# A change to a kernel

A Trainium2 kernel in Tile for eight cores. Each change is traced through the code before it is run; then its result is given, and at the end why.

## The inputs

From the reference program:

~~~python
D_MODEL = 1024
BATCH = 1
SEQ = 1024
DEPTH = 1
ATTN_WIDTH = D_MODEL // 2
ATTN_HEAD_DIM = 64
ATTN_QK_DIM = ATTN_HEAD_DIM // 2
ATTN_HEADS = ATTN_WIDTH // ATTN_HEAD_DIM
POOL_WIDTH = D_MODEL // 4
POOL_WINDOWS = (2, 4, 8, 16)
POOL_GROUPS = len(POOL_WINDOWS)
POOL_GROUP_DIM = POOL_WIDTH // POOL_GROUPS
CONV_WIDTH = D_MODEL // 4
CONV_GROUPS = 4
CONV_K = 3
MIX_WIDTH = ATTN_WIDTH + POOL_WIDTH + CONV_WIDTH
IN_WIDTH = 3 * ATTN_WIDTH + POOL_WIDTH + 3 * CONV_WIDTH
D_FF = ((8 * D_MODEL // 3 + 255) // 256) * 256
Q_BLOCK = 128
EPS = 1e-6
kernel_name = "hymba_style_diffattn_pool_shortconv_encoder"
_drawn_inputs = setup_float32
def setup_float32(seed: int = 0) -> dict:
    key = jax.random.key(0)
    ks = jax.random.split(key, 20)
    f32 = jnp.float32
    n = lambda k, shape, s: jax.random.normal(k, shape, f32) * s
    return {
        "x": n(ks[0], (BATCH, SEQ, D_MODEL), 1.0),
        "c": n(ks[1], (BATCH, D_MODEL), 1.0),
        "w_ada": n(ks[2], (DEPTH, D_MODEL, 6 * D_MODEL), D_MODEL ** -0.5),
        "b_ada": n(ks[3], (DEPTH, 6 * D_MODEL), 0.02),
        "g_mix": 1.0 + n(ks[4], (DEPTH, D_MODEL), 0.1),
        "w_in": n(ks[5], (DEPTH, D_MODEL, IN_WIDTH), D_MODEL ** -0.5),
        "lambda_q1": n(ks[6], (DEPTH, ATTN_QK_DIM), 0.1),
        "lambda_k1": n(ks[7], (DEPTH, ATTN_QK_DIM), 0.1),
        "lambda_q2": n(ks[8], (DEPTH, ATTN_QK_DIM), 0.1),
        "lambda_k2": n(ks[9], (DEPTH, ATTN_QK_DIM), 0.1),
        "g_subln": 1.0 + n(ks[10], (DEPTH, ATTN_WIDTH), 0.1),
        "w_pool": n(ks[11], (DEPTH, POOL_GROUPS, POOL_GROUP_DIM, POOL_GROUP_DIM), POOL_GROUP_DIM ** -0.5),
        "pool_scale": 1.0 + n(ks[12], (DEPTH, POOL_WIDTH), 0.1),
        "conv_w": n(ks[13], (DEPTH, CONV_K, CONV_WIDTH), 0.5),
        "w_out": n(ks[14], (DEPTH, MIX_WIDTH, D_MODEL), MIX_WIDTH ** -0.5),
        "g_ffn": 1.0 + n(ks[15], (DEPTH, D_MODEL), 0.1),
        "w_gate_up": n(ks[16], (DEPTH, D_MODEL, 2 * D_FF), D_MODEL ** -0.5),
        "w_down": n(ks[17], (DEPTH, D_FF, D_MODEL), D_FF ** -0.5),
        "g_final": 1.0 + n(ks[18], (D_MODEL,), 0.1),
    }
def setup_float32(seed=0):
    import zlib
    import numpy as np
    out = dict(_drawn_inputs(seed))
    spreads = {}
    factors = {'lambda_q1': 8.0, 'lambda_k1': 8.0, 'lambda_q2': 6.15, 'lambda_k2': 8.0}
    for name, (base, spread) in spreads.items():
        noise = np.random.default_rng([zlib.crc32(name.encode()), seed]).standard_normal(out[name].shape)
        drawn = base * np.exp(spread * noise) if base else spread * noise
        out[name] = __import__('jax').numpy.asarray(drawn.astype(out[name].dtype))
    for name, factor in factors.items():
        out[name] = (out[name] * factor).astype(out[name].dtype)
    return out
def setup_inputs():
    return {k: jnp.asarray(v).astype(jnp.bfloat16) for k, v in setup_float32(0).items()}
~~~

## The kernel

This version passes the check below.

~~~python
import contextlib
import numpy as np
import ml_dtypes
from concourse import bass, mybir
BF = mybir.dt.bfloat16
F32 = mybir.dt.float32
AF = mybir.ActivationFunctionType
ALU = mybir.AluOpType
AX = mybir.AxisListType
ds = bass.ds
EPS = 1e-6
LAMBDA_INIT = 0.2
QSCALE = 32 ** -0.5
GROUPS = [list(range(8))]
A8 = ("core_a", "core_b", "hbm")
def input_shard_spec():
    return {
        "x": (None, A8, None),
        "c": (None, A8),
        "w_ada": (None, A8, None),
        "g_subln": (None, A8),
    }
def _tables():
    bf = ml_dtypes.bfloat16
    pos = np.arange(1024)
    blk, r = (pos // 128) * 128.0, (pos % 128) * 1.0
    one = np.ones(1024)
    aug = np.zeros((8, 5, 3, 1024))
    ct = np.zeros((8, 128, 2, 128))
    edge = np.zeros((8, 128, 258))
    sel = np.zeros((128, 2, 128))
    for p in range(128):
        for h in range(2):
            sel[p, h, (p % 64) + 64 * h] = 1.0
    for h in range(8):
        s = 2.0 ** (-(h + 1))
        aug[h, :, 0] = [0 * one, -s * blk, -s * r, one, one]
        aug[h, :, 1] = [one, one, one, s * blk, s * r]
        aug[h, :, 2] = [one, -one, -one, -s * blk, -s * r]
        k = np.arange(128)[:, None]
        q = np.arange(128)[None, :]
        ck = -2.0 * s * np.maximum(0, k - q)
        for p in range(128):
            for hh in range(2):
                ct[h, p, hh] = ck[(p % 64) + 64 * hh]
        edge[h, :, 0] = float(h > 0)
        edge[h, :, 1] = float(h < 7)
        t = h * 128 + np.arange(128)
        for g, w in enumerate((2, 4, 8, 16)):
            lo = np.clip(t - w // 2, 0, 1024)
            hi = np.clip(t + w - w // 2, 0, 1024)
            b = 64 * (g % 2)
            edge[h, b:b + 64, 2 + 128 * (g // 2):130 + 128 * (g // 2)] = 1.0 / (hi - lo)
    return dict(
        aug=aug.astype(bf), ct=ct.astype(bf), sel=sel.astype(bf),
        ident=np.eye(128).astype(bf), edge=edge.astype(np.float32),
    )
def kernel(tc, ins, outs):
    with contextlib.ExitStack() as es:
        _body(tc, ins, outs, es)
def _body(tc, ins, outs, es):
    nc = tc.nc
    T = {k: nc.inline_tensor(v, name="tab_" + k) for k, v in _tables().items()}
    x, w_in, w_ada = ins["x"][0], ins["w_in"][0], ins["w_ada"][0]
    w_out, w_gu, w_dn = ins["w_out"][0], ins["w_gate_up"][0], ins["w_down"][0]
    out = outs[0][0]
    PE, ACT, DVE, POOL, SP = nc.tensor, nc.scalar, nc.vector, nc.gpsimd, nc.sync
    SYNC = mybir.DependencyInfo(mybir.DependencyClass.Sync, mybir.DependencyReason.DATA)
    per = es.enter_context(tc.sbuf_pool(name="per", bufs=1))
    wk = es.enter_context(tc.sbuf_pool(name="wk", bufs=2))
    wts = es.enter_context(tc.sbuf_pool(name="wts", bufs=1))
    early = contextlib.ExitStack()
    ea = early.enter_context(tc.sbuf_pool(name="ea", bufs=1))
    mid = es.enter_context(tc.sbuf_pool(name="mid", bufs=1, side="right"))
    wpo = es.enter_context(tc.sbuf_pool(name="wpo", bufs=1, side="right"))
    attn = contextlib.ExitStack()
    at_ = attn.enter_context(tc.sbuf_pool(name="at_", bufs=1, side="right"))
    es.enter_context(tc.manual_schedule())
    ACT.preload_act_table_set("natural_log_exp_and_others")
    wz = per.tile([128, 512], BF, name="wz")
    DVE.memset(wz[:], 0.0)
    xo = per.tile([128, 1024], BF, name="xo")
    SP.dma_start(out=xo[:], in_=x)
    crow = per.tile([1, 128], BF, name="crow")
    SP.dma_start(out=crow[:], in_=ins["c"][:, :])
    ident = per.tile([128, 128], BF, name="ident")
    SP.dma_start(out=ident[:], in_=T["ident"][:, :])
    wa = ea.tile([128, 48, 128], BF, name="wa")
    adav = w_ada.rearrange("p (m c) -> p m c", c=128)
    SP.dma_start(out=wa[:, 0:16, :], in_=adav[:, 0:16, :])
    pid = SP.partition_id()
    pid_g = POOL.partition_id()
    wr = ea.tile([128, 8, 192], BF, name="wr")
    for s in range(3):
        SP.dma_start(out=wr[:, :, s * 64:(s + 1) * 64],
                     in_=w_in[:, ds(pid * 64 + s * 512, 64)].rearrange("(j p) c -> p j c", p=128))
    sm = per.tile([72, 128], BF, name="sm")
    for (o, n, src) in ((0, 48, ins["b_ada"][0]), (48, 8, ins["g_mix"][0]), (56, 8, ins["g_ffn"][0]),
                        (64, 6, ins["conv_w"][0].rearrange("k c -> (k c)")), (70, 2, ins["pool_scale"][0])):
        ACT.dma_start(out=sm[o:o + n, :], in_=src.rearrange("(a p) -> a p", p=128))
    QK = at_.tile([128, 3, 1024], BF, name="QK")
    for p in range(2):
        POOL.memset(QK[64 * p + 32:64 * p + 64], 0.0)
    for p in range(2):
        SP.dma_start(out=QK[64 * p + 32:64 * p + 37], in_=T["aug"][ds(pid, 1)].rearrange("o a b c -> (o a) b c"))
    CT = at_.tile([128, 2, 128], BF, name="CT")
    SP.dma_start(out=CT[:], in_=T["ct"][ds(pid, 1)].rearrange("o a b c -> (o a) b c"))
    SEL = at_.tile([128, 2, 128], BF, name="SEL")
    SP.dma_start(out=SEL[:], in_=T["sel"][:, :, :])
    lv = per.tile([128, 4, 32], BF, name="lv")
    for i, nm in enumerate(("lambda_q1", "lambda_k1", "lambda_q2", "lambda_k2")):
        SP.dma_start(out=lv[:, i, :], in_=ins[nm][0].partition_broadcast(128))
    gb = per.tile([128, 64], BF, name="gb")
    SP.dma_start(out=gb[:], in_=ins["g_subln"][0].partition_broadcast(128))
    edge = mid.tile([128, 258], F32, name="edge")
    SP.dma_start(out=edge[:], in_=T["edge"][ds(pid, 1)].rearrange("o a b -> (o a) b"))
    wbd = mid.tile([128, 2, 128], BF, name="wbd")
    POOL.memset(wbd[:], 0.0)
    for g in range(4):
        b = 64 * (g % 2)
        SP.dma_start(out=wbd[b:b + 64, g // 2, b:b + 64], in_=ins["w_pool"][0, g])
    bulk, issued = [], []
    wpc = wpo.tile([128, 8, 1024], BF, name="wpc", offset=0)
    wo = wpo.tile([128, 8, 1024], BF, name="wo", offset=16384)
    NT = [(i * 512, 512) for i in range(5)] + [(2560, 256)]
    NF = len(NT)
    gsrc = w_gu.rearrange("(j p) c -> p j c", p=128)
    wg, wd = {}, {}
    for h in range(2):
        bulk.append(lambda h=h: SP.dma_start(out=wa[:, 16 + 16 * h:32 + 16 * h, :], in_=adav[:, 16 + 16 * h:32 + 16 * h, :]))
    for h in range(2):
        bulk.append(lambda h=h: SP.dma_start(out=wpc[:, 4 * h:4 * h + 4, :], in_=w_in[512 * h:512 * h + 512, 1536:2560].rearrange("(j p) c -> p j c", p=128)))
    for h in range(2):
        bulk.append(lambda h=h: SP.dma_start(out=wo[:, 4 * h:4 * h + 4, :], in_=w_out[512 * h:512 * h + 512, :].rearrange("(j p) c -> p j c", p=128)))
    def q_gu(pool, i):
        def go(b, h):
            o, n = NT[i]
            if i not in wg:
                wg[i] = pool().tile([128, 2, 8, n], BF, name=f"wg{i}")
            return SP.dma_start(out=wg[i][:, b, 4 * h:4 * h + 4], in_=gsrc[:, 4 * h:4 * h + 4, 2816 * b + o:2816 * b + o + n])
        for b in range(2):
            for h in range(2):
                bulk.append(lambda b=b, h=h: go(b, h))
    def q_dn(i):
        def go(h):
            o, n = NT[i]
            nj = n // 128
            if i not in wd:
                wd[i] = (pools["late1"].tile([128, nj, 1024], BF, name=f"wd{i}") if i < 4 else
                         wpo.tile([128, nj, 1024], BF, name=f"wd{i}", offset=20480 + 8192 * (i - 4)))
            s = slice(h * nj // 2, (h + 1) * nj // 2)
            return SP.dma_start(out=wd[i][:, s], in_=w_dn[o + s.start * 128:o + s.stop * 128, :].rearrange("(j p) c -> p j c", p=128))
        for h in range(2):
            bulk.append(lambda h=h: go(h))
    pools = {}
    for i in range(NF):
        q_gu((lambda: wts) if i < 4 else (lambda: pools["late2"]) if i == 4 else (lambda: pools["late1"]), i)
        if i > 0:
            q_dn(i - 1)
    q_dn(NF - 1)
    gfb = per.tile([128, 1024], BF, name="gfb")
    bulk.append(lambda: SP.dma_start(out=gfb[:], in_=ins["g_final"][:].partition_broadcast(128)))
    def pump(n, after=None):
        for _ in range(min(n, len(bulk))):
            d = bulk.pop(0)()
            if len(issued) >= 3:
                tc.add_manual_dep(d.ins, issued[-3].ins.name, SYNC, reason="pace")
            if after is not None:
                tc.add_manual_dep(d.ins, after.ins.name, SYNC, reason="gate")
                after = None
            issued.append(d)
    eps = per.tile([128, 1], F32, name="eps")
    DVE.memset(eps[:], EPS)
    one11 = per.tile([1, 1], BF, name="one11")
    DVE.memset(one11[:], 1.0)
    vaug = at_.tile([128, 8, 2, 65], BF, name="vaug")
    DVE.memset(vaug[:, :, :, 64:65], 1.0)
    G = ea.tile([128, 2, 10, 512], BF, name="G")
    for e in (0, 9):
        POOL.memset(G[:, :, e, :], 0.0)
    def rsqrt(dst, ss, n, tag):
        ln = wk.tile([128, dst.shape[1]], F32, name="ln", tag="ln" + tag)
        ACT.activation(out=ln[:], in_=ss, func=AF.Ln, bias=eps[:], scale=1.0 / n)
        return ACT.activation(out=dst, in_=ln[:], func=AF.Exp, scale=-0.5)
    xoT = per.tile([128, 8, 128], BF, name="xoT")
    madA = ea.tile([128, 8, 16], F32, name="madA")
    madB = per.tile([128, 8, 32], F32, name="madB")
    mpA = per.tile([128, 16], F32, name="mpA")
    mpB = per.tile([128, 32], F32, name="mpB")
    smT = per.tile([128, 72], F32, name="smT")
    modsA = per.tile([128, 16], F32, name="modsA")
    modsB = per.tile([128, 32], F32, name="modsB")
    A1 = per.tile([128, 8], F32, name="A1")
    A2 = per.tile([128, 8], F32, name="A2")
    sh1b = per.tile([128, 8], BF, name="sh1b")
    ps = es.enter_context(tc.psum_pool(name="ps", bufs=1))
    BK = 2048
    pst = ps.tile([128, 512], F32, name="pst", offset=0)
    tp = ps.tile([128, 8, 128], BF, name="tp", offset=BK)
    smp = ps.tile([128, 72], BF, name="smp", offset=2 * BK)
    pq = [ps.tile([128, 512], F32, name=f"pq{h}", offset=(3 + h) * BK) for h in range(2)]
    pvb = ps.tile([128, 64], F32, name="pvb", offset=5 * BK)
    pv = ps.tile([128, 8, 64], F32, name="pv", offset=6 * BK)
    def warm(pt, n):
        for _ in range(n):
            PE.matmul(pt[:], lhsT=wz[:, 0:128], rhs=wz[:], start=True, stop=True)
    dmy = ps.tile([128, 512], F32, name="dmy", offset=7 * BK)
    PE.matmul(pst[:, 0:1], lhsT=crow[:], rhs=one11[:], start=True, stop=True)
    ce = per.tile([128, 1], F32, name="ce")
    cact = per.tile([128, 1], BF, name="cact")
    ss = per.tile([128, 2], F32, name="ss")
    junk = wk.tile([128, 1024], BF, name="junk", bufs=1)
    ACT.activation(out=junk[:, 0:512], in_=xo[:, 0:512], func=AF.Square, accum_out=ss[:, 0:1])
    DVE.scalar_tensor_tensor(out=junk[:, 512:1024], in0=xo[:, 512:1024], scalar=1.0, in1=xo[:, 512:1024],
                             op0=ALU.mult, op1=ALU.mult, accum_out=ss[:, 1:2])
    sst = per.tile([128, 1], F32, name="sst")
    DVE.tensor_tensor(out=sst[:], in0=ss[:, 0:1], in1=ss[:, 1:2], op=ALU.add)
    rs = per.tile([128, 1], F32, name="rs")
    rsqrt(rs[:], sst[:], 1024, "x")
    ACT.activation(out=ce[:], in_=pst[:, 0:1], func=AF.Exp, scale=-1.0)
    xs = wk.tile([128, 1024], BF, name="xs", bufs=1)
    for h in range(2):
        DVE.tensor_scalar(out=xs[:, h * 512:(h + 1) * 512], in0=xo[:, h * 512:(h + 1) * 512], scalar1=rs[:], scalar2=None, op0=ALU.mult)
    DVE.tensor_scalar(out=ce[:], in0=ce[:], scalar1=1.0, scalar2=None, op0=ALU.add)
    DVE.reciprocal(out=ce[:], in_=ce[:])
    DVE.tensor_tensor(out=cact[:], in0=pst[:, 0:1], in1=ce[:], op=ALU.mult)
    warm(dmy, 8)
    for j in range(8):
        PE.transpose(out=tp[:, j, :], in_=xs[:, j * 128:(j + 1) * 128], identity=ident[:])
    for m in range(16):
        PE.matmul(pst[:, 16 + m:17 + m], lhsT=wa[:, m, :], rhs=cact[:], start=True, stop=True)
    PE.transpose(out=smp[:], in_=sm[:], identity=ident[0:72, 0:72])
    warm(dmy, 10)
    DVE.tensor_copy(out=xoT[:, 0:4, :], in_=tp[:, 0:4, :])
    ACT.copy(out=xoT[:, 4:8, :], in_=tp[:, 4:8, :])
    DVE.tensor_copy(out=mpA[:], in_=pst[:, 16:32])
    ACT.copy(out=smT[:], in_=smp[:])
    with tc.collective(replica_groups=GROUPS, shared_outs=[madA[:], G[:, 0, 1:9, :], G[:, 1, 1:9, :]], sems=3) as cc:
        s0, s1, s2 = cc.sems
        pat = "R p f -> S p R f"
        i0 = cc.remote_dma_broadcast_einops(madA[:], mpA[:], remote_sem=s0, repeat=pat)
        i1 = cc.remote_dma_broadcast_einops(G[:, 0, 1:9, :], xoT[:, 0:4, :].rearrange("p a b -> p (a b)"), remote_sem=s1, repeat=pat)
        i2 = cc.remote_dma_broadcast_einops(G[:, 1, 1:9, :], xoT[:, 4:8, :].rearrange("p a b -> p (a b)"), remote_sem=s2, repeat=pat)
        cc.wait_inc(s0, i0, acquire=[madA[:]])
        cc.wait_inc(s1, i1, acquire=[G[:, 0, 1:9, :]])
        cc.wait_inc(s2, i2, acquire=[G[:, 1, 1:9, :]])
    DVE.tensor_reduce(out=modsA[:], in_=madA[:].rearrange("p r m -> p m r"), axis=AX.X, op=ALU.add)
    DVE.tensor_tensor(out=modsA[:], in0=modsA[:], in1=smT[:, 0:16], op=ALU.add)
    DVE.scalar_tensor_tensor(out=A1[:], in0=modsA[:, 8:16], scalar=1.0, in1=smT[:, 48:56], op0=ALU.add, op1=ALU.mult)
    DVE.tensor_copy(out=sh1b[:], in_=modsA[:, 0:8])
    ws = ea.tile([128, 8, 192], BF, name="ws")
    for j in range(8):
        if j % 5 < 3:
            DVE.tensor_scalar(out=ws[:, j, :], in0=wr[:, j, :], scalar1=A1[:, j:j + 1], scalar2=None, op0=ALU.mult)
        else:
            ACT.activation(out=ws[:, j, :], in_=wr[:, j, :], func=AF.Copy, scale=A1[:, j:j + 1])
    for j in range(8):
        PE.matmul(pst[:, 64:65], lhsT=wr[:, j, 0:128], rhs=sh1b[:, j:j + 1], start=(j == 0), stop=(j == 7))
    for j in range(8):
        PE.matmul(pvb[:], lhsT=sh1b[:, j:j + 1].to_broadcast([128, 128]), rhs=wr[:, j, 128:192], start=(j == 0), stop=(j == 7))
    qkb = per.tile([128, 1], F32, name="qkb")
    qkbs = per.tile([128, 1], F32, name="qkbs")
    vb = per.tile([128, 64], F32, name="vb")
    DVE.tensor_copy(out=qkb[:], in_=pst[:, 64:65])
    DVE.tensor_scalar(out=qkbs[:], in0=qkb[:], scalar1=QSCALE, scalar2=None, op0=ALU.mult)
    DVE.tensor_copy(out=vb[:], in_=pvb[:])
    lp = per.tile([128, 2, 32], F32, name="lp")
    ls = per.tile([128, 2], F32, name="ls")
    neglam = per.tile([128, 1], F32, name="neglam")
    gbs = per.tile([128, 64], F32, name="gbs")
    lv2 = lv[:].rearrange("p (a b) f -> p a b f", b=2)
    DVE.tensor_tensor(out=lp[:], in0=lv2[:, :, 0, :], in1=lv2[:, :, 1, :], op=ALU.mult)
    DVE.tensor_reduce(out=ls[:], in_=lp[:], axis=AX.X, op=ALU.add)
    ACT.activation(out=ls[:], in_=ls[:], func=AF.Exp)
    DVE.scalar_tensor_tensor(out=neglam[:], in0=ls[:, 1:2], scalar=-LAMBDA_INIT, in1=ls[:, 0:1],
                             op0=ALU.add, op1=ALU.subtract)
    DVE.tensor_scalar(out=gbs[:], in0=gb[:], scalar1=1.0 - LAMBDA_INIT, scalar2=None, op0=ALU.mult)
    hown = mid.tile([128, 8, 144], BF, name="hown")
    for j in range(8):
        DVE.tensor_scalar(out=hown[:, j, 8:136], in0=xoT[:, j, :], scalar1=A1[:, j:j + 1], scalar2=modsA[:, j:j + 1],
                          op0=ALU.mult, op1=ALU.add)
    Gv = G[:].rearrange("p a r (j c) -> p a r j c", c=128)
    def qk(j0, j1, h):
        for j in range(j0, j1):
            last = PE.matmul(pq[h][:], lhsT=ws[:, j, 0:128], rhs=Gv[:, j // 4, 1 + 4 * h:5 + 4 * h, j % 4, :],
                             start=(j == 0), stop=(j == 7), skip_group_check=True)
        return last
    qk(0, 4, 1)
    qk(0, 4, 0)
    gate = qk(4, 8, 1)
    qk(4, 8, 0)
    pump(7, after=gate)
    for h in (1, 0):
        sl = slice(h * 512, (h + 1) * 512)
        for p in range(2):
            q0, k0 = 32 * p, 64 + 32 * p
            if h == 1:
                ACT.activation(out=QK[64 * p:64 * p + 32, 1, sl], in_=pq[h][k0:k0 + 32, :], func=AF.Identity,
                               bias=qkb[k0:k0 + 32, :])
                ACT.activation(out=QK[64 * p:64 * p + 32, 0, sl], in_=pq[h][q0:q0 + 32, :], func=AF.Identity,
                               bias=qkbs[q0:q0 + 32, :], scale=QSCALE)
            else:
                DVE.tensor_scalar(out=QK[64 * p:64 * p + 32, 1, sl], in0=pq[h][k0:k0 + 32, :],
                                  scalar1=qkb[k0:k0 + 32, :], scalar2=None, op0=ALU.add)
        for p in range(2):
            q0 = 32 * p
            if h == 0:
                DVE.tensor_scalar(out=QK[64 * p:64 * p + 32, 0, sl], in0=pq[h][q0:q0 + 32, :],
                                  scalar1=QSCALE, scalar2=qkbs[q0:q0 + 32, :], op0=ALU.mult, op1=ALU.add)
            POOL.tensor_copy(out=QK[64 * p:64 * p + 32, 2, sl], in_=QK[64 * p:64 * p + 32, 1, sl])
    def vproj(i0, i1):
        for i in range(i0, i1):
            for j in range(8):
                PE.matmul(pv[:, i, :], lhsT=Gv[:, j // 4, 1 + i, j % 4, :], rhs=ws[:, j, 128:192],
                          start=(j == 0), stop=(j == 7))
    halo = mid.tile([128, 8, 2, 8], BF, name="halo")
    for a in range(2):
        js = slice(4 * a, 4 * a + 4)
        POOL.tensor_copy(out=halo[:, js, 0, :], in_=Gv[:, a, ds(pid_g, 1), :, 120:128].rearrange("p o j c -> p (o j) c"))
        POOL.tensor_copy(out=halo[:, js, 1, :], in_=Gv[:, a, ds(pid_g + 2, 1), :, 0:8].rearrange("p o j c -> p (o j) c"))
    hv = halo[:].rearrange("p j s c -> p j (s c)")
    POOL.tensor_tensor(out=hv, in0=hv, in1=A1[:].unsqueeze(2).to_broadcast([128, 8, 16]), op=ALU.mult)
    POOL.tensor_tensor(out=hv, in0=hv, in1=modsA[:, 0:8].unsqueeze(2).to_broadcast([128, 8, 16]), op=ALU.add)
    for e in range(2):
        POOL.tensor_scalar(out=hown[:, :, 136 * e:136 * e + 8], in0=halo[:, :, e, :], scalar1=edge[:, e:e + 1],
                           scalar2=None, op0=ALU.mult)
    asend = per.tile([128, 8, 64], BF, name="asend")
    arecv = per.tile([128, 8, 64], BF, name="arecv")
    mixT = per.tile([128, 8, 128], BF, name="mixT")
    gt1b = per.tile([128, 1024], BF, name="gt1b")
    gt2b = per.tile([128, 1024], BF, name="gt2b")
    AT = at_.tile([128, 8, 64], F32, name="AT")
    asq = per.tile([128, 8], F32, name="asq")
    ars = per.tile([128, 8], F32, name="ars")
    mT = per.tile([32, 128], BF, name="mT")
    up = mid.tile([128, 2, 144], F32, name="up")
    xc = mid.tile([128, 2, 144], F32, name="xc")
    cc_ = mid.tile([128, 2, 144], F32, name="cc_")
    bg = mid.tile([128, 2, 144], F32, name="bg")
    yc = mid.tile([128, 2, 128], F32, name="yc")
    Stiles = {}
    red = {}
    PT = {}
    def S(t, p, h):
        qt = 7 - t
        if (t, p, h) not in Stiles:
            Stiles[t, p, h] = ps.tile([128, 512], F32, name="S", offset=0, bufs=3)
        s = Stiles[t, p, h]
        r0 = 64 * p
        R = slice(r0, r0 + 64)
        qs = slice(qt * 128, (qt + 1) * 128)
        a, b = h * 512, (h + 1) * 512
        d0, d1 = qt * 128, (qt + 1) * 128
        if a < d0:
            e = min(b, d0)
            PE.matmul(s[:, 0:e - a], lhsT=QK[R, 0, qs], rhs=QK[R, 1, a:e], start=True, stop=True)
        if b > d1:
            z = max(a, d1)
            PE.matmul(s[:, z - a:512], lhsT=QK[R, 0, qs], rhs=QK[R, 2, z:b], start=True, stop=True)
        if a <= d0 < b:
            PE.matmul(s[:, d0 - a:d1 - a], lhsT=QK[R, 0, qs], rhs=QK[R, 1, d0:d1], start=True, stop=False)
            for hh in range(2):
                PE.matmul(s[:, d0 - a:d1 - a], lhsT=CT[r0:r0 + 64, hh, :], rhs=SEL[r0:r0 + 64, hh, :],
                          start=False, stop=(hh == 1))
    def mx(t, p, h):
        if t not in red:
            red[t] = wk.tile([128, 2, 2], F32, name="red")
        DVE.tensor_reduce(out=red[t][:, p, h:h + 1], in_=Stiles.pop((t, p, h))[:], axis=AX.X, op=ALU.max)
    nms = {}
    def nmax(t):
        nms[t] = wk.tile([128, 2], BF, name="nm")
        DVE.tensor_reduce(out=nms[t][:], in_=red.pop(t)[:], axis=AX.X, op=ALU.max, negate=True)
    OB = {}
    def ob():
        if not OB:
            OB[0] = ps.tile([128, 512], F32, name="OB", offset=6 * BK)
        return OB[0]
    def mr(t):
        qt = 7 - t
        for p in range(2):
            r = 64 * p + 32
            PE.matmul(ob()[r:r + 1, 384:512], lhsT=nms[t][:, p:p + 1], rhs=ident[:], start=True, stop=True)
        nms.pop(t)
    def mrc(t):
        qt = 7 - t
        for p in range(2):
            r = 64 * p + 32
            ACT.copy(out=QK[r:r + 1, 0, qt * 128:(qt + 1) * 128], in_=ob()[r:r + 1, 384:512])
    ST = {}
    def st(t, g):
        qt = 7 - t
        for p in range(2):
            ST[t, g, p] = ps.tile([128, 4, 128], F32, name="ST", offset=3 * BK, bufs=3)
        qs = slice(qt * 128, (qt + 1) * 128)
        for ki in range(4):
            kt = 4 * g + ki
            ks = slice(kt * 128, (kt + 1) * 128)
            for p in range(2):
                r0 = 64 * p
                R = slice(r0, r0 + 64)
                PE.matmul(ST[t, g, p][:, ki, :], lhsT=QK[R, 2 if kt > qt else 1, ks], rhs=QK[R, 0, qs],
                          start=True, stop=(kt != qt))
                if kt == qt:
                    for hh in range(2):
                        PE.matmul(ST[t, g, p][:, ki, :], lhsT=SEL[r0:r0 + 64, hh, :], rhs=CT[r0:r0 + 64, hh, :],
                                  start=False, stop=(hh == 1))
    def ex(t, g):
        if t not in PT:
            PT[t] = at_.tile([128, 2, 8, 128], BF, name="PT", bufs=2)
        for p in range(2):
            ACT.activation(out=PT[t][:, p, 4 * g:4 * g + 4, :], in_=ST.pop((t, g, p))[:], func=AF.Exp)
    def pvm(t):
        o = 192 * (t % 2)
        for p in range(2):
            for kt in range(8):
                PE.matmul(ob()[:, o + 65 * p:o + 65 * p + 65], lhsT=PT[t][:, p, kt, :], rhs=vaug[:, kt, p, :],
                          start=(kt == 0), stop=(kt == 7))
        PT.pop(t)
    def comb(t):
        o = 192 * (t % 2)
        O = ob()[:, o:o + 130].rearrange("q (p c) -> q p c", p=2)
        rc = wk.tile([128, 2], F32, name="rc")
        DVE.reciprocal(out=rc[:], in_=O[:, :, 64])
        yield
        tt = wk.tile([128, 64], F32, name="tt")
        DVE.tensor_scalar(out=tt[:], in0=O[:, 0, 0:64], scalar1=rc[:, 0:1], scalar2=None, op0=ALU.mult)
        yield
        DVE.scalar_tensor_tensor(out=AT[:, t, :], in0=O[:, 1, 0:64], scalar=rc[:, 1:2], in1=tt[:], op0=ALU.mult, op1=ALU.add)
        yield
        jk = wk.tile([128, 64], F32, name="jk")
        DVE.scalar_tensor_tensor(out=jk[:], in0=AT[:, t, :], scalar=1.0, in1=AT[:, t, :], op0=ALU.mult, op1=ALU.mult,
                                 accum_out=asq[:, t:t + 1])
        yield
    def subln(t0, t1):
        rsqrt(ars[:, t0:t1], asq[:, t0:t1], 64, "a")
        for t in range(t0, t1):
            DVE.scalar_tensor_tensor(out=asend[:, 7 - t, :], in0=AT[:, t, :], scalar=ars[:, t:t + 1],
                                     in1=gbs[:], op0=ALU.mult, op1=ALU.mult)
    def misc(dt=F32, n=512):
        return ps.tile([128, n], dt, name="misc", offset=7 * BK)
    def f_ada():
        pt = misc()
        for m in range(32):
            PE.matmul(pt[:, m:m + 1], lhsT=wa[:, 16 + m, :], rhs=cact[:], start=True, stop=True)
        yield
        ACT.copy(out=mpB[:], in_=pt[:, 0:32])
        with tc.collective(replica_groups=GROUPS, shared_outs=[madB[:]], sems=1) as cc:
            inc = cc.remote_dma_broadcast_einops(madB[:], mpB[:], remote_sem=cc.sems[0], repeat="R p f -> S p R f")
            cc.wait_inc(cc.sems[0], inc, acquire=[madB[:]])
    def f_mods():
        DVE.tensor_reduce(out=modsB[:], in_=madB[:].rearrange("p r m -> p m r"), axis=AX.X, op=ALU.add)
        DVE.tensor_tensor(out=modsB[:], in0=modsB[:], in1=smT[:, 16:48], op=ALU.add)
        DVE.scalar_tensor_tensor(out=A2[:], in0=modsB[:, 16:24], scalar=1.0, in1=smT[:, 56:64], op0=ALU.add, op1=ALU.mult)
        mb = wk.tile([128, 32], BF, name="mb")
        DVE.tensor_copy(out=mb[:], in_=modsB[:])
        pt = misc(BF, 128)
        PE.transpose(out=pt[0:32, :], in_=mb[:], identity=ident[:])
        yield
        ACT.copy(out=mT[:], in_=pt[0:32, :])
    def f_row(m0, dst, h):
        pt = misc()
        for jj in range(4):
            m = m0 + 4 * h + jj
            PE.matmul(pt[:, jj * 128:(jj + 1) * 128], lhsT=ident[0:32, m:m + 1].to_broadcast([32, 128]), rhs=mT[:],
                      start=True, stop=True)
        yield
        ACT.copy(out=dst[:, h * 512:(h + 1) * 512], in_=pt[:])
    def f_pc(m, dst, then=None):
        pt = misc()
        for j in range(8):
            PE.matmul(pt[:, 0:144], lhsT=wpc[:, j, m * 128:(m + 1) * 128], rhs=hown[:, j, :], start=(j == 0), stop=(j == 7))
        yield
        ACT.copy(out=dst, in_=pt[:, 0:144])
        if then:
            then()
    s2t = mid.tile([128, 2, 143], F32, name="s2t")
    s4t = mid.tile([128, 2, 141], F32, name="s4t")
    s8t = mid.tile([128, 137], F32, name="s8t")
    s16t = mid.tile([128, 129], F32, name="s16t")
    dT = mid.tile([128, 2, 128], BF, name="dT")
    def f_pool():
        POOL.tensor_tensor(out=s2t[:], in0=up[:, :, 0:143], in1=up[:, :, 1:144], op=ALU.add)
        POOL.tensor_tensor(out=s4t[:], in0=s2t[:, :, 0:141], in1=s2t[:, :, 2:143], op=ALU.add)
        POOL.tensor_tensor(out=s8t[:], in0=s4t[:, 1, 0:137], in1=s4t[:, 1, 4:141], op=ALU.add)
        POOL.tensor_tensor(out=s16t[:], in0=s8t[:, 0:129], in1=s8t[:, 8:137], op=ALU.add)
        tot = [s2t[0:64, 0, 7:135], s4t[64:128, 0, 6:134], s8t[0:64, 4:132], s16t[64:128, 0:128]]
        for g in range(4):
            P = slice(64 * (g % 2), 64 * (g % 2) + 64)
            m_ = wk.tile([128, 128], F32, name="m_")
            c0 = 2 + 128 * (g // 2)
            POOL.tensor_tensor(out=m_[P, :], in0=tot[g], in1=edge[P, c0:c0 + 128], op=ALU.mult)
            POOL.tensor_tensor(out=dT[P, g // 2, :], in0=m_[P, :], in1=up[P, g // 2, 8:136], op=ALU.subtract)
    def f_conv(t):
        u = wk.tile([128, 144], F32, name="u")
        POOL.tensor_tensor(out=u[:], in0=cc_[:, t, :], in1=xc[:, t, :], op=ALU.mult)
        tm = wk.tile([128, 128], F32, name="tm")
        POOL.tensor_scalar(out=yc[:, t, :], in0=u[:, 7:135], scalar1=smT[:, 64 + t:65 + t], scalar2=None, op0=ALU.mult)
        for k in (1, 2):
            POOL.tensor_scalar(out=tm[:], in0=u[:, 7 + k:135 + k], scalar1=smT[:, 64 + 2 * k + t:65 + 2 * k + t], scalar2=None, op0=ALU.mult)
            POOL.tensor_tensor(out=yc[:, t, :], in0=yc[:, t, :], in1=tm[:], op=ALU.add)
        POOL.tensor_tensor(out=mixT[:, 6 + t, :], in0=yc[:, t, :], in1=bg[:, t, 8:136], op=ALU.mult)
    def f_wbd():
        pt = misc()
        for t in range(2):
            PE.matmul(pt[:, t * 128:(t + 1) * 128], lhsT=wbd[:, t, :], rhs=dT[:, t, :], start=True, stop=True)
        yield
        for t in range(2):
            ACT.activation(out=mixT[:, 4 + t, :], in_=pt[:, t * 128:(t + 1) * 128], func=AF.Copy, scale=smT[:, 70 + t:71 + t])
    fillB = {0: f_ada(), 1: f_pc(1, up[:, 1, :], f_pool), 2: f_pc(4, cc_[:, 0, :]), 3: f_pc(2, bg[:, 0, :], lambda: f_conv(0)),
             4: f_pc(5, cc_[:, 1, :]), 5: f_row(0, gt1b, 0), 6: f_wbd()}
    fillA = {0: f_pc(0, up[:, 0, :]), 1: f_pc(6, xc[:, 0, :]), 2: f_mods(), 3: f_pc(7, xc[:, 1, :]),
             4: f_pc(3, bg[:, 1, :], lambda: f_conv(1)), 5: f_row(0, gt1b, 1)}
    blocks = ((0, 1), (1, 1), (0, 0), (1, 0))
    for b in blocks[0:2]:
        S(0, *b)
    vproj(0, 4)
    for b in blocks[0:2]:
        mx(0, *b)
    for b in blocks[2:4]:
        S(0, *b)
        mx(0, *b)
    nmax(0)
    vproj(4, 8)
    for b in blocks[0:2]:
        S(1, *b)
    DVE.tensor_tensor(out=vaug[:, :, 0, 0:64], in0=pv[:], in1=vb[:].unsqueeze(1).to_broadcast([128, 8, 64]), op=ALU.add)
    mr(0)
    mrc(0)
    DVE.tensor_scalar(out=vaug[:, :, 1, 0:64], in0=vaug[:, :, 0, 0:64], scalar1=neglam[:], scalar2=None, op0=ALU.mult)
    none = iter(())
    fa = none
    for t in range(8):
        cb = comb(t - 1) if t > 0 else none
        st(t, 0)
        if t < 7:
            S(t + 1, *blocks[2])
            mx(t + 1, *blocks[0])
            mx(t + 1, *blocks[1])
        ex(t, 0)
        for _ in fa:
            pass
        if t > 0:
            pvm(t - 1)
        next(cb, None)
        st(t, 1)
        if t < 7:
            S(t + 1, *blocks[3])
            mx(t + 1, *blocks[2])
            next(cb, None)
            mx(t + 1, *blocks[3])
            next(cb, None)
            nmax(t + 1)
        for _ in cb:
            pass
        ex(t, 1)
        if t == 5:
            subln(0, 4)
        if t == 7:
            subln(4, 7)
        if t < 6:
            S(t + 2, *blocks[0])
        fb = fillB.get(t, none)
        next(fb, None)
        if t < 6:
            S(t + 2, *blocks[1])
        for _ in fb:
            pass
        if t == 1:
            early.close()
            pools["late1"] = es.enter_context(tc.sbuf_pool(name="late1", bufs=1, reuse_waits="tile"))
            pump(9)
        if t < 7:
            mr(t + 1)
            mrc(t + 1)
        fa = fillA.get(t, none)
        next(fa, None)
    pvm(7)
    for _ in comb(7):
        pass
    subln(7, 8)
    for h in range(2):
        for _ in f_row(24, gt2b, h):
            pass
    attn.close()
    pools["late2"] = es.enter_context(tc.sbuf_pool(name="late2", bufs=1, side="right", reuse_waits="tile"))
    with tc.collective(replica_groups=GROUPS, shared_outs=[arecv[:]], sems=1) as cc:
        inc = cc.remote_dma_broadcast_einops(arecv[:], asend[:], remote_sem=cc.sems[0], rearrange="R p S f -> S p R f")
        cc.wait_inc(cc.sems[0], inc, acquire=[arecv[:]])
    h2T = xoT
    x1 = per.tile([128, 1024], F32, name="x1")
    py = [ps.tile([128, 512], F32, name=f"py{h}", offset=h * BK) for h in range(2)]
    pa = ps.tile([128, 4, 128], BF, name="pa", offset=2 * BK)
    for h in range(2):
        for n, j in enumerate((4, 5, 6, 7)):
            PE.matmul(py[h][:], lhsT=mixT[:, j, :], rhs=wo[:, j, h * 512:(h + 1) * 512], start=(n == 0), stop=False,
                      skip_group_check=True)
    warm(ps.tile([128, 512], F32, name="dmy2", offset=4 * BK), 2)
    av = arecv[:].rearrange("p r f -> p (r f)")
    for j in range(4):
        gate = PE.transpose(out=pa[:, j, :], in_=av[:, j * 128:(j + 1) * 128], identity=ident[:])
    pump(100, after=gate)
    DVE.tensor_copy(out=mixT[:, 0:4, :], in_=pa[:])
    s1v = per.tile([128, 4], F32, name="s1v")
    for h in range(2):
        for j in range(4):
            PE.matmul(py[h][:], lhsT=mixT[:, j, :], rhs=wo[:, j, h * 512:(h + 1) * 512], start=False, stop=(j == 3), skip_group_check=True)
    for h in range(2):
        sl = [slice(h * 512 + q * 256, h * 512 + (q + 1) * 256) for q in range(2)]
        for q in range(2):
            DVE.tensor_tensor(out=x1[:, sl[q]], in0=py[h][:, q * 256:(q + 1) * 256], in1=gt1b[:, sl[q]], op=ALU.mult)
        for q in range(2):
            DVE.tensor_tensor(out=x1[:, sl[q]], in0=x1[:, sl[q]], in1=xo[:, sl[q]], op=ALU.add)
            jk2 = wk.tile([128, 1024], BF, name="junk", bufs=1)
            ACT.activation(out=jk2[:, 0:256], in_=x1[:, sl[q]], func=AF.Square, accum_out=s1v[:, 2 * h + q:2 * h + q + 1])
    s1t = per.tile([128, 1], F32, name="s1t")
    r1 = per.tile([128, 1], F32, name="r1")
    DVE.tensor_reduce(out=s1t[:], in_=s1v[:], axis=AX.X, op=ALU.add)
    rsqrt(r1[:], s1t[:], 1024, "1")
    xs = wk.tile([128, 1024], BF, name="xs", bufs=1)
    pa2 = [ps.tile([128, 5, 128], BF, name="pa2a", offset=3 * BK), ps.tile([128, 3, 128], BF, name="pa2b", offset=4 * BK)]
    for h in range(2):
        DVE.tensor_scalar(out=xs[:, h * 512:(h + 1) * 512], in0=x1[:, h * 512:(h + 1) * 512], scalar1=r1[:], scalar2=None, op0=ALU.mult)
    where = {0: (0, 0), 1: (1, 0), 2: (0, 1), 3: (1, 1), 4: (0, 2), 5: (0, 3), 6: (1, 2), 7: (0, 4)}
    for j in range(8):
        b, k = where[j]
        PE.transpose(out=pa2[b][:, k, :], in_=xs[:, j * 128:(j + 1) * 128], identity=ident[:])
    for j in range(8):
        b, k = where[j]
        if b == 0:
            DVE.tensor_scalar(out=h2T[:, j, :], in0=pa2[b][:, k, :], scalar1=A2[:, j:j + 1], scalar2=modsB[:, 8 + j:9 + j],
                              op0=ALU.mult, op1=ALU.add)
        else:
            ACT.activation(out=h2T[:, j, :], in_=pa2[b][:, k, :], func=AF.Identity, scale=A2[:, j:j + 1],
                           bias=modsB[:, 8 + j:9 + j])
    ACT.preload_act_table_set("silu_and_others")
    pgu = [[ps.tile([128, 4, 128], F32, name=f"pgu{b}{i}", offset=(4 + 2 * i + b) * BK) for b in range(2)] for i in range(2)]
    pd = [ps.tile([128, 512], F32, name=f"pd{h}", offset=h * BK) for h in range(2)]
    aT = {}
    def gateup(i):
        o, n = NT[i]
        nj = n // 128
        t = pgu[i % 2]
        for b in range(2):
            for f in range(nj):
                for j in range(8):
                    PE.matmul(t[b][:, f, :], lhsT=wg[i][:, b, j, f * 128:(f + 1) * 128], rhs=h2T[:, j, :],
                              start=(j == 0), stop=(j == 7))
        sg = wk.tile([128, 4, 128], F32, name="sg")
        ACT.activation(out=sg[:, 0:nj], in_=t[0][:, 0:nj], func=AF.Silu)
        aT[i] = wk.tile([128, 4, 128], BF, name="aT")
        DVE.tensor_tensor(out=aT[i][:, 0:nj], in0=t[1][:, 0:nj], in1=sg[:, 0:nj], op=ALU.mult)
    def down(i, h):
        nj = NT[i][1] // 128
        for j in range(nj):
            PE.matmul(pd[h][:], lhsT=aT[i][:, j, :], rhs=wd[i][:, j, h * 512:(h + 1) * 512],
                      start=(i == 0 and j == 0), stop=(i == NF - 1 and j == nj - 1), skip_group_check=True)
    for i in range(NF):
        gateup(i)
        if 0 < i < NF - 1:
            for h in range(2):
                down(i - 1, h)
    ACT.preload_act_table_set("natural_log_exp_and_others")
    x2 = wpo.tile([128, 1024], F32, name="x2", offset=16384)
    s2v = per.tile([128, 2], F32, name="s2v")
    for h in range(2):
        down(NF - 2, h)
        down(NF - 1, h)
        sl = slice(h * 512, (h + 1) * 512)
        DVE.tensor_tensor(out=x2[:, sl], in0=pd[h][:], in1=gt2b[:, sl], op=ALU.mult)
        DVE.tensor_tensor(out=x2[:, sl], in0=x2[:, sl], in1=x1[:, sl], op=ALU.add)
        jk2 = wk.tile([128, 1024], BF, name="junk", bufs=1)
        ACT.activation(out=jk2[:, 0:512], in_=x2[:, sl], func=AF.Square, accum_out=s2v[:, h:h + 1])
    s2s = per.tile([128, 1], F32, name="s2s")
    r2 = per.tile([128, 1], F32, name="r2")
    DVE.tensor_tensor(out=s2s[:], in0=s2v[:, 0:1], in1=s2v[:, 1:2], op=ALU.add)
    rsqrt(r2[:], s2s[:], 1024, "1")
    osb = wk.tile([128, 1024], BF, name="xs", bufs=1)
    for h in range(2):
        sl = slice(h * 512, (h + 1) * 512)
        os_ = osb[:, sl]
        ev = wpo.tile([128, 8, 512], BF, name=f"ev{h}", offset=8192 * h)
        DVE.scalar_tensor_tensor(out=os_, in0=x2[:, sl], scalar=r2[:], in1=gfb[:, sl], op0=ALU.mult, op1=ALU.mult)
        with tc.collective(replica_groups=GROUPS, shared_outs=[ev[:]], sems=1) as cc:
            inc = cc.remote_dma_broadcast_einops(ev[:], os_, remote_sem=cc.sems[0], repeat="R p f -> S p R f")
            cc.wait_inc(cc.sems[0], inc, acquire=[ev[:]])
        SP.dma_start(out=out[:, sl].rearrange("(r p) f -> p r f", p=128), in_=ev[:])
~~~

## The check

Each version is built for the chip and then run in the instruction-level simulator with its race detector on. The run must end, and the outputs must be finite and agree with the reference within bounds. A version can fail by a data race, a semaphore race, a deadlock, NaN or inf, wrong values, a read of memory that it has not written, or a refusal by the build. The simulator fills memory that was never written with NaN and refuses most reads of bytes that still belong to an earlier tile. Tile gives a tile its slot at its first write; tiles of one tag take their slots in the order in which the code first writes them, while other ready work may be reordered; a deadlock over slots is found when the kernel is built. The race detector takes semaphore waits and drains, with what follows from them, as order. Queue order serves between TensorE's matmuls and transposes, except in the row-tile case below; on another engine it does not order a compute instruction's write after an earlier compute instruction's read, whatever the distance. It also counts as data races, when nothing orders them, two engines on one PSUM bank and 32-partition quadrant, reads included; two matmuls from different row tiles of one tiling mode into one bank and quadrant; and two Pool instructions in which different Q7 cores both read or both write the same 16 partitions, the cores being counted from each operand's start partition. A wait on an engine's compute instruction covers its earlier compute instructions. Most reads of SBUF or PSUM bytes last written under another tensor's name are refused, padding included.

## Change 1, to the kernel above

~~~diff
--- before.py
+++ after.py
@@ -90,17 +90,24 @@
     SP.dma_start(out=wa[:, 0:16, :], in_=adav[:, 0:16, :])
     pid = SP.partition_id()
     pid_g = POOL.partition_id()
+    G = ea.tile([128, 2, 10, 512], BF, name="G")
+    Gv = G[:].rearrange("p a r (j c) -> p a r j c", c=128)
+    for a in range(2):
+        POOL.memset(Gv[:, a, 0, :, 120:128], 0.0)
+        POOL.memset(Gv[:, a, 9, :, 0:8], 0.0)
+    sm = per.tile([72, 128], BF, name="sm")
+    for (o, n, src) in ((0, 48, ins["b_ada"][0]), (48, 8, ins["g_mix"][0]), (56, 8, ins["g_ffn"][0]),
+                        (64, 6, ins["conv_w"][0].rearrange("k c -> (k c)")), (70, 2, ins["pool_scale"][0])):
+        POOL.dma_start(out=sm[o:o + n, :], in_=src.rearrange("(a p) -> a p", p=128))
+    wbd = mid.tile([128, 2, 128], BF, name="wbd")
+    POOL.memset(wbd[:], 0.0)
+    QK = at_.tile([128, 3, 1024], BF, name="QK")
+    for p in range(2):
+        POOL.memset(QK[64 * p + 32:64 * p + 64].rearrange("p a b -> p (a b)").bitcast(F32), 0.0)
     wr = ea.tile([128, 8, 192], BF, name="wr")
     for s in range(3):
         SP.dma_start(out=wr[:, :, s * 64:(s + 1) * 64],
                      in_=w_in[:, ds(pid * 64 + s * 512, 64)].rearrange("(j p) c -> p j c", p=128))
-    sm = per.tile([72, 128], BF, name="sm")
-    for (o, n, src) in ((0, 48, ins["b_ada"][0]), (48, 8, ins["g_mix"][0]), (56, 8, ins["g_ffn"][0]),
-                        (64, 6, ins["conv_w"][0].rearrange("k c -> (k c)")), (70, 2, ins["pool_scale"][0])):
-        ACT.dma_start(out=sm[o:o + n, :], in_=src.rearrange("(a p) -> a p", p=128))
-    QK = at_.tile([128, 3, 1024], BF, name="QK")
-    for p in range(2):
-        POOL.memset(QK[64 * p + 32:64 * p + 64], 0.0)
     for p in range(2):
         SP.dma_start(out=QK[64 * p + 32:64 * p + 37], in_=T["aug"][ds(pid, 1)].rearrange("o a b c -> (o a) b c"))
     CT = at_.tile([128, 2, 128], BF, name="CT")
@@ -114,8 +121,6 @@
     SP.dma_start(out=gb[:], in_=ins["g_subln"][0].partition_broadcast(128))
     edge = mid.tile([128, 258], F32, name="edge")
     SP.dma_start(out=edge[:], in_=T["edge"][ds(pid, 1)].rearrange("o a b -> (o a) b"))
-    wbd = mid.tile([128, 2, 128], BF, name="wbd")
-    POOL.memset(wbd[:], 0.0)
     for g in range(4):
         b = 64 * (g % 2)
         SP.dma_start(out=wbd[b:b + 64, g // 2, b:b + 64], in_=ins["w_pool"][0, g])
@@ -175,9 +180,6 @@
     DVE.memset(one11[:], 1.0)
     vaug = at_.tile([128, 8, 2, 65], BF, name="vaug")
     DVE.memset(vaug[:, :, :, 64:65], 1.0)
-    G = ea.tile([128, 2, 10, 512], BF, name="G")
-    for e in (0, 9):
-        POOL.memset(G[:, :, e, :], 0.0)
     def rsqrt(dst, ss, n, tag):
         ln = wk.tile([128, dst.shape[1]], F32, name="ln", tag="ln" + tag)
         ACT.activation(out=ln[:], in_=ss, func=AF.Ln, bias=eps[:], scale=1.0 / n)
@@ -200,31 +202,31 @@
     smp = ps.tile([128, 72], BF, name="smp", offset=2 * BK)
     pq = [ps.tile([128, 512], F32, name=f"pq{h}", offset=(3 + h) * BK) for h in range(2)]
     pvb = ps.tile([128, 64], F32, name="pvb", offset=5 * BK)
-    pv = ps.tile([128, 8, 64], F32, name="pv", offset=6 * BK)
+    pv = ps.tile([128, 8, 64], F32, name="pv", offset=7 * BK)
     def warm(pt, n):
         for _ in range(n):
             PE.matmul(pt[:], lhsT=wz[:, 0:128], rhs=wz[:], start=True, stop=True)
-    dmy = ps.tile([128, 512], F32, name="dmy", offset=7 * BK)
+    dmy = ps.tile([128, 512], F32, name="dmy", offset=6 * BK)
+    warm(dmy, 8)
     PE.matmul(pst[:, 0:1], lhsT=crow[:], rhs=one11[:], start=True, stop=True)
     ce = per.tile([128, 1], F32, name="ce")
     cact = per.tile([128, 1], BF, name="cact")
     ss = per.tile([128, 2], F32, name="ss")
     junk = wk.tile([128, 1024], BF, name="junk", bufs=1)
     ACT.activation(out=junk[:, 0:512], in_=xo[:, 0:512], func=AF.Square, accum_out=ss[:, 0:1])
+    ACT.activation(out=ce[:], in_=pst[:, 0:1], func=AF.Exp, scale=-1.0)
     DVE.scalar_tensor_tensor(out=junk[:, 512:1024], in0=xo[:, 512:1024], scalar=1.0, in1=xo[:, 512:1024],
                              op0=ALU.mult, op1=ALU.mult, accum_out=ss[:, 1:2])
     sst = per.tile([128, 1], F32, name="sst")
     DVE.tensor_tensor(out=sst[:], in0=ss[:, 0:1], in1=ss[:, 1:2], op=ALU.add)
     rs = per.tile([128, 1], F32, name="rs")
     rsqrt(rs[:], sst[:], 1024, "x")
-    ACT.activation(out=ce[:], in_=pst[:, 0:1], func=AF.Exp, scale=-1.0)
-    xs = wk.tile([128, 1024], BF, name="xs", bufs=1)
-    for h in range(2):
-        DVE.tensor_scalar(out=xs[:, h * 512:(h + 1) * 512], in0=xo[:, h * 512:(h + 1) * 512], scalar1=rs[:], scalar2=None, op0=ALU.mult)
     DVE.tensor_scalar(out=ce[:], in0=ce[:], scalar1=1.0, scalar2=None, op0=ALU.add)
     DVE.reciprocal(out=ce[:], in_=ce[:])
     DVE.tensor_tensor(out=cact[:], in0=pst[:, 0:1], in1=ce[:], op=ALU.mult)
-    warm(dmy, 8)
+    xs = wk.tile([128, 1024], BF, name="xs", bufs=1)
+    for h in range(2):
+        DVE.tensor_scalar(out=xs[:, h * 512:(h + 1) * 512], in0=xo[:, h * 512:(h + 1) * 512], scalar1=rs[:], scalar2=None, op0=ALU.mult)
     for j in range(8):
         PE.transpose(out=tp[:, j, :], in_=xs[:, j * 128:(j + 1) * 128], identity=ident[:])
     for m in range(16):
@@ -264,22 +266,10 @@
     DVE.tensor_copy(out=qkb[:], in_=pst[:, 64:65])
     DVE.tensor_scalar(out=qkbs[:], in0=qkb[:], scalar1=QSCALE, scalar2=None, op0=ALU.mult)
     DVE.tensor_copy(out=vb[:], in_=pvb[:])
-    lp = per.tile([128, 2, 32], F32, name="lp")
-    ls = per.tile([128, 2], F32, name="ls")
-    neglam = per.tile([128, 1], F32, name="neglam")
-    gbs = per.tile([128, 64], F32, name="gbs")
-    lv2 = lv[:].rearrange("p (a b) f -> p a b f", b=2)
-    DVE.tensor_tensor(out=lp[:], in0=lv2[:, :, 0, :], in1=lv2[:, :, 1, :], op=ALU.mult)
-    DVE.tensor_reduce(out=ls[:], in_=lp[:], axis=AX.X, op=ALU.add)
-    ACT.activation(out=ls[:], in_=ls[:], func=AF.Exp)
-    DVE.scalar_tensor_tensor(out=neglam[:], in0=ls[:, 1:2], scalar=-LAMBDA_INIT, in1=ls[:, 0:1],
-                             op0=ALU.add, op1=ALU.subtract)
-    DVE.tensor_scalar(out=gbs[:], in0=gb[:], scalar1=1.0 - LAMBDA_INIT, scalar2=None, op0=ALU.mult)
     hown = mid.tile([128, 8, 144], BF, name="hown")
     for j in range(8):
         DVE.tensor_scalar(out=hown[:, j, 8:136], in0=xoT[:, j, :], scalar1=A1[:, j:j + 1], scalar2=modsA[:, j:j + 1],
                           op0=ALU.mult, op1=ALU.add)
-    Gv = G[:].rearrange("p a r (j c) -> p a r j c", c=128)
     def qk(j0, j1, h):
         for j in range(j0, j1):
             last = PE.matmul(pq[h][:], lhsT=ws[:, j, 0:128], rhs=Gv[:, j // 4, 1 + 4 * h:5 + 4 * h, j % 4, :],
@@ -308,6 +298,17 @@
                 DVE.tensor_scalar(out=QK[64 * p:64 * p + 32, 0, sl], in0=pq[h][q0:q0 + 32, :],
                                   scalar1=QSCALE, scalar2=qkbs[q0:q0 + 32, :], op0=ALU.mult, op1=ALU.add)
             POOL.tensor_copy(out=QK[64 * p:64 * p + 32, 2, sl], in_=QK[64 * p:64 * p + 32, 1, sl])
+    lp = per.tile([128, 2, 32], F32, name="lp")
+    ls = per.tile([128, 2], F32, name="ls")
+    neglam = per.tile([128, 1], F32, name="neglam")
+    gbs = per.tile([128, 64], F32, name="gbs")
+    lv2 = lv[:].rearrange("p (a b) f -> p a b f", b=2)
+    DVE.tensor_tensor(out=lp[:], in0=lv2[:, :, 0, :], in1=lv2[:, :, 1, :], op=ALU.mult)
+    DVE.tensor_reduce(out=ls[:], in_=lp[:], axis=AX.X, op=ALU.add)
+    ACT.activation(out=ls[:], in_=ls[:], func=AF.Exp)
+    DVE.scalar_tensor_tensor(out=neglam[:], in0=ls[:, 1:2], scalar=-LAMBDA_INIT, in1=ls[:, 0:1],
+                             op0=ALU.add, op1=ALU.subtract)
+    DVE.tensor_scalar(out=gbs[:], in0=gb[:], scalar1=1.0 - LAMBDA_INIT, scalar2=None, op0=ALU.mult)
     def vproj(i0, i1):
         for i in range(i0, i1):
             for j in range(8):
@@ -511,21 +512,22 @@
     fillA = {0: f_pc(0, up[:, 0, :]), 1: f_pc(6, xc[:, 0, :]), 2: f_mods(), 3: f_pc(7, xc[:, 1, :]),
              4: f_pc(3, bg[:, 1, :], lambda: f_conv(1)), 5: f_row(0, gt1b, 1)}
     blocks = ((0, 1), (1, 1), (0, 0), (1, 0))
-    for b in blocks[0:2]:
+    for b in blocks[0:3]:
         S(0, *b)
     vproj(0, 4)
-    for b in blocks[0:2]:
+    mx(0, *blocks[0])
+    S(0, *blocks[3])
+    for b in blocks[1:3]:
         mx(0, *b)
-    for b in blocks[2:4]:
-        S(0, *b)
-        mx(0, *b)
-    nmax(0)
-    vproj(4, 8)
     for b in blocks[0:2]:
         S(1, *b)
-    DVE.tensor_tensor(out=vaug[:, :, 0, 0:64], in0=pv[:], in1=vb[:].unsqueeze(1).to_broadcast([128, 8, 64]), op=ALU.add)
+    mx(0, *blocks[3])
+    nmax(0)
+    S(1, *blocks[2])
     mr(0)
     mrc(0)
+    vproj(4, 8)
+    DVE.tensor_tensor(out=vaug[:, :, 0, 0:64], in0=pv[:], in1=vb[:].unsqueeze(1).to_broadcast([128, 8, 64]), op=ALU.add)
     DVE.tensor_scalar(out=vaug[:, :, 1, 0:64], in0=vaug[:, :, 0, 0:64], scalar1=neglam[:], scalar2=None, op0=ALU.mult)
     none = iter(())
     fa = none
@@ -533,8 +535,8 @@
         cb = comb(t - 1) if t > 0 else none
         st(t, 0)
         if t < 7:
-            S(t + 1, *blocks[2])
             mx(t + 1, *blocks[0])
+            S(t + 1, *blocks[3])
             mx(t + 1, *blocks[1])
         ex(t, 0)
         for _ in fa:
@@ -544,7 +546,6 @@
         next(cb, None)
         st(t, 1)
         if t < 7:
-            S(t + 1, *blocks[3])
             mx(t + 1, *blocks[2])
             next(cb, None)
             mx(t + 1, *blocks[3])
@@ -563,6 +564,7 @@
         next(fb, None)
         if t < 6:
             S(t + 2, *blocks[1])
+            S(t + 2, *blocks[2])
         for _ in fb:
             pass
         if t == 1:
~~~

### Trace

1. The hunks, in order.
- Setup: `G` and `Gv` are made earlier. The memsets of whole slots 0 and 9 become `Gv[:, a, 0, :, 120:128]` and `Gv[:, a, 9, :, 0:8]`. The five `sm` loads go from ACT to POOL. The `wbd` memset moves up, and the `QK` memset is written through `.bitcast(F32)`.
- PSUM: `pv` moves from bank 6 to 7, `dmy` from 7 to 6.
- Start: `warm(dmy, 8)` moves first; the Exp into `ce` and the `cact` chain move ahead of `xs`.
- The lambda block (`lp`, `ls`, `neglam`, `gbs`) moves behind the QK evacuation.
- Prologue and loop: the order of `S`, `mx`, `mr`, `vproj` and the `vaug` add changes; tag `S` keeps 3 slots (banks 0-2).

2. Is any byte of `G` now read that nothing writes? The `qk` reads take slots `1 + 4 * h:5 + 4 * h`, so 1-4 and 5-8; `vproj` reads `1 + i`, 1-8. The collective writes `G[:, a, 1:9, :]`. Slots 0 and 9 are touched only by halo. On core 0, `ds(pid_g, 1)` is slot 0 with columns 120:128 of each j; on core 7, `ds(pid_g + 2, 1)` is slot 9 with columns 0:8. For both values of `a` the memsets cover exactly those, over 4 j each. Core 3 reads slots 3 and 5, both from the collective. The zeros are finite, so the later multiply by `edge` = 0 gives zero. Every byte read has a writer.

3. Is the narrow memset legal? `Gv[:, a, 0, :, 120:128]` is [128, 4, 8], bf16 in SBUF, partitions in dim 0, steps inside the row. POOL may write SBUF. The collective writes other bytes of `G`, so neither overwrites the other.

4. The bitcast memset: `QK[64 * p + 32:64 * p + 64]` is [32, 3, 1024] bf16, contiguous per partition; flattened it is 3072 bf16, 6144 bytes, so 1536 fp32. The start is the start of the tile's row, hence 4-byte aligned, as the Trainium skill's SBUF page asks (a multiple of the element size). Zero has the same bits in both dtypes. Rows 32-63 and 96-127 are cleared. The `aug` DMA then writes rows 32-36 and 96-100 and must follow the memset; it is still later in the code and on the same tensor `QK`. The ordering rests on the view keeping its tensor, which a view normally does. The ranges are the old ones.

5. Do the Pool memsets set different Q7 cores on the same data? `G` and `wbd` start at partition 0. The `QK` memsets start at 32 and 96, on bytes that no other Pool instruction writes: the later `POOL.tensor_copy` writes rows 0-31 and 64-95. So no bytes are written by two cores; but the check goes by 16 partitions, and on partitions 32-63 and 96-127 these memsets set different cores, so they need an order between them, likely Tile's waits. `wbd` is cleared before its four SP loads, still in code order.

6. The `sm` loads from POOL: source and destination are both bf16, so no cast or transpose; the Trainium skill's DMA page lets GpSimd issue plain loads. Rows 0-48, 48-56, 56-64, 64-70 and 70-72 fill all 72, and `PE.transpose(out=smp[:], in_=sm[:]...)` reads after them with Tile's waits. The POOL work ahead of them is memsets with no dependency on SP, so no cycle.

7. Space: the tiles in each SBUF pool are the same set with the same sizes; only first-write order differs. No sum changes.

8. Start block. `wz` is memset before `warm(dmy, 8)`. PE writes `pst[:, 0:1]`, ACT's Exp reads it, DVE's `cact` reads it after `ce`, and the 16 matmuls into `pst[:, 16 + m:17 + m]` need `cact`. ACT and DVE reads of bank 0 are thus chained through `ce`, and the later PE writes come behind both. DVE waits for ACT's Exp, which needs only `crow`; ACT's `rsqrt` waits for `sst`, which precedes the `ce` add on DVE. No circle.

9. Lambda block. `neglam` is read first by the second `vaug` instruction and `gbs` first in `subln`; both are written before. ACT's Exp of `ls` sits behind the h = 1 evacuations, which need only `qk(4, 8, 1)` and `qkb`; DVE's lambda work sits behind its h = 0 evacuations. Closed by those finishing from PE alone.

10. Slots of tag `S` by hand, prologue. S(0,b0), S(0,b1), S(0,b2) take s0, s1, s2. `mx(0, *blocks[0])` frees s0; S(0,b3) takes s0. The loop over `blocks[1:3]` frees s1 and s2; S(1,b0) and S(1,b1) take them. `mx(0, *blocks[3])` frees s0 and S(1,b2) takes it. Each fourth write has its freeing read earlier in code.

11. Loop. t = 0: `mx(1,b0)` frees s1, S(1,b3) takes s1, `mx(1,b1)`, `mx(1,b2)`, `mx(1,b3)` free s2, s0, s1. Then S(2,b0), S(2,b1), S(2,b2) take s2, s0, s1. t = 3 repeats the rotation with S(4,b3) and S(5,b0..b2). t = 5 writes S(7,b0..b2); t = 6 does `mx(7,b0)`, S(7,b3) and the rest; t = 7 does none. Every (t, block) pair is written once and popped once. All four reductions precede `nmax`. No slot deadlock.

12. Row tiles: S with p = 0 and p = 1 are different row tiles (partitions 0 and 64). Slot s0 goes from p = 0 (S(0,b0)) to p = 1 (S(0,b3)). Could they meet in bank 0? PE's second write waits for the DVE reduction, which waited for the first matmuls, so a semaphore chain orders them. The same holds at each reuse.

13. Early S and the `QK` rows: `mrc(t)` overwrites row 64p+32 of `QK[.., 0, qt]`. `mrc(0)` writes columns 896:1024; S(0, all) are finished because `nmax(0)` needs all four reductions. S(1,b2) reads query columns 768:896, untouched. In the loop, S(t+2,b2) reads qt = 5-t while `mrc(t + 1)` writes qt = 6-t: disjoint. S(0,b2) needs keys 0:512, written by DVE's h = 0 evacuation, earlier in code.

14. Banks 6 and 7. `OB` in bank 6 is first written by `mr(0)`; the former owner `dmy` was written only by PE and never read, so PE queue order suffices (both are full 128-row matmuls). `mrc(0)` reads only `ob()[r:r + 1, 384:512]`, written under `OB`. While ACT reads bank 6, PE runs `vproj(4, 8)` in bank 7. No collision.

15. Does `pv` meet `misc`, also bank 7? All eight `pv[:, i, :]` groups are written by `vproj(0, 4)` and `vproj(4, 8)`, each closed before the next starts, so a cleared `has_written` bit harms nothing (the Trainium skill's PSUM page). The `vaug` add reads `pv`, and the first `misc` is `f_ada` at t = 0, later. DVE's add waits on PE's `vproj(4, 8)`, behind `mr(0)`, which needs `nmax(0)`, which is ahead of the add on DVE. No cycle; `vaug` is ready well before `pvm(0)` at t = 1.

16. Forecast: no fault found. The riskiest new access is halo's read of the narrowed edge slots of `G`, closed by the memsets over 120:128 and 0:8 for both `a`; next is the three-slot rotation, closed by `mx(t + 1, *blocks[0])` standing ahead of `S(t + 1, *blocks[3])`. The residual doubt is how the bitcast view is tracked. A pass is forecast.

Verdict before the run: it passes the check (chance of passing: 86 in 100).

### Result

The version passed the check.

## Why change 1 passed

A near version deadlocked:

~~~text
concourse.bass_interp.DeadlockException: Deadlock detected!
Tile OB_462 (needed by I-463, InstMatmult from kernel.py::383) is waiting for a slot of tag 'offset=12288 bytes=2048 bufs=1 align_bytes=32' of pool 'ps' (bufs=1); all of that tag's slots are held by pv_200.
If the tiles on a line above must be live at the same time, raise bufs= for their tag or give some of them another tag.
If tiles on the same bytes must be live at the same time, give one of them other bytes, for example with offset= or a larger ring window.
Core 0, ins I-464, InstMatmult from kernel.py::383 deadlocked waiting for instruction I-463, InstMatmult from kernel.py::383 to start in instruction I-464
[cut]
~~~

From that version to this one:

~~~diff
--- before.py
+++ after.py
@@ -203,9 +203,9 @@
     pq = [ps.tile([128, 512], F32, name=f"pq{h}", offset=(3 + h) * BK) for h in range(2)]
     pvb = ps.tile([128, 64], F32, name="pvb", offset=5 * BK)
-    pv = ps.tile([128, 8, 64], F32, name="pv", offset=6 * BK)
+    pv = ps.tile([128, 8, 64], F32, name="pv", offset=7 * BK)
     def warm(pt, n):
         for _ in range(n):
             PE.matmul(pt[:], lhsT=wz[:, 0:128], rhs=wz[:], start=True, stop=True)
-    dmy = ps.tile([128, 512], F32, name="dmy", offset=7 * BK)
+    dmy = ps.tile([128, 512], F32, name="dmy", offset=6 * BK)
     warm(dmy, 8)
     PE.matmul(pst[:, 0:1], lhsT=crow[:], rhs=one11[:], start=True, stop=True)
~~~

The place most likely to break is the prologue. `mr(0)` now stands ahead of `vproj(4, 8)` and of the `vaug` add. `mr(0)` makes the first write of `OB`, at `offset=6 * BK`, which is byte 12288.

In the near version `pv` also sat at `offset=6 * BK`. Its release needs its last accessors: the second `vproj` call and the `vaug` add that reads `pv[:]`. Both come after `mr(0)` in code, and the second `vproj` call follows it on PE. So `OB` waited for `pv`, and `pv` waited for PE work queued behind `OB`'s first write. The message says this: `OB_462` waits for the slot of `offset=12288`, held by `pv_200`. The rule comes from the message and from Tile's handling of slots.

The line that holds here is `pv = ps.tile([128, 8, 64], F32, name="pv", offset=7 * BK)`. Bank 6 now belongs first to `dmy`, written only by `warm` and finished long before `mr(0)`. Bank 7 passes from `pv` to `misc`, first written by `f_ada` at t = 0, after the `vaug` add in code.

In the kernel before the change, `pv` in bank 6 was safe because `vproj(4, 8)` and the `vaug` add preceded `mr(0)`.

On a chip. No chip run of this version is shown, and a pass in the simulator leaves that open.

The trace in hindsight. The forecast was right. Steps 14 and 15 decided it: bank 6 goes from `dmy` to `OB`, bank 7 from `pv` to `misc`, with the `vaug` add ahead of the first `misc`. They did not say that the reordered prologue makes the old placement impossible. Step 16 ranked the halo read and the `S` rotation as riskiest; the near version shows the greater risk was the owner of bank 6 at `mr(0)`.

A recount of step 11 agrees with it: at t = 0 `mx(1,b0)` frees s1, then `mx(1,b1)`, `mx(1,b2)` and `mx(1,b3)` free s2, s0 and s1. Step 9 is false in "need only `qk(4, 8, 1)` and `qkb`" and in "from PE alone": the h = 1 evacuations into `QK[64 * p:64 * p + 32, 0, sl]` also read `qkbs`, and DVE writes both `qkb` and `qkbs`. Both writes stand ahead of the evacuations and the lambda block on DVE, so there is still no cycle. Step 8's "needs only `crow`" likewise leaves out `one11`, which DVE fills earlier, and the Square of `xo` ahead of the Exp on ACT; its conclusion stands. The pass settles step 4's doubt about the bitcast view.

To carry over. When a change moves the first write of a PSUM tile ahead of other work, check that the earlier tile at that offset has all its accessors before that write in code, above all those on the same engine's queue.
